# A change to a kernel

A Trainium2 kernel in raw Bass. Each change is traced through the code before it is run; then its result is given, and at the end why.

## The inputs

From the reference program:

~~~python
D_MODEL = 1024
BATCH = 1
SEQ = 512
DEPTH = 2
N_MIXERS = 4
D_FF = 2816
NORM_EPS = 1e-6
N_SUBLAYERS = 3
N_ADA = 3 * N_SUBLAYERS
POOL_WINDOWS = (2, 4, 8, 16)
POOL_GROUP = D_MODEL // len(POOL_WINDOWS)
POOL_MAX_W = max(POOL_WINDOWS)
FOX_HEADS = 16
FOX_HEAD_DIM = D_MODEL // FOX_HEADS
FOX_BLOCK = 128
S5_GROUP = 16
S5_GROUPS = D_MODEL // S5_GROUP
S5_STATE = 64
S5_DT_MIN = 1e-3
S5_DT_MAX = 1e-1
CONV_WIDTH = 3
LAYERS_PER_MIXER = tuple(len(range(m, DEPTH, N_MIXERS)) for m in range(N_MIXERS))
N_BRANCH = 4
BRANCH_WIDTH = 256
MLA_HEADS = 4
MLA_Q_LORA = 384
MLA_KV_LORA = 128
MLA_NOPE = 64
MLA_ROPE = 32
MLA_V = 64
FNET_GROUPS = 4
FNET_GROUP_DIM = 64
DIFF_HEADS = 4
DIFF_HEAD_DIM = 32
HGRN_HEADS = 4
HGRN_KEY_DIM = 64
HGRN_VAL_DIM = 64
HGRN_CHUNK = 64
D_FF_2 = -(-8 * D_MODEL // (3 * 256)) * 256
ROPE_THETA = 10000.0
Q_BLOCK = 128
EPS = 1e-6
IN_TOTAL = sum(IN_WIDTHS)
_drawn_inputs = setup_inputs
def setup_inputs(seed=0):
    out = dict(first_inputs(seed))
    for name, value in second_inputs(seed + 1).items():
        if name != "x":
            out[name + "_2"] = value
    return out
def setup_inputs(seed=0):
    import zlib
    import numpy as np
    out = dict(_drawn_inputs(seed))
    spreads = {}
    factors = {'norm_g': 3.896,
     'pool_scale': 3.194,
     'fox_q_gain': 8.0,
     'fox_k_gain': 8.0,
     'ln_mix_2': 3.004,
     'mla_g_qa_2': 8.0,
     'mla_g_kva_2': 8.0,
     'mla_g_qn_2': 8.0,
     'mla_g_kn_2': 8.0,
     'diff_g_qn_2': 8.0,
     'diff_g_kn_2': 8.0,
     'diff_g_sub_2': 33.15,
     'hgrn_g_on_2': 30.564,
     'ln_ffn_2': 4.047,
     'diff_lk2_2': 3.165}
    for name, (base, spread) in spreads.items():
        noise = np.random.default_rng([zlib.crc32(name.encode()), seed]).standard_normal(out[name].shape)
        drawn = base * np.exp(spread * noise) if base else spread * noise
        out[name] = jnp.asarray(drawn.astype(out[name].dtype))
    for name, factor in factors.items():
        out[name] = (out[name] * factor).astype(out[name].dtype)
    return out
~~~

## The kernel

This version passes the check below. Parts that the changes do not touch are left out, as marked.

~~~python
from contextlib import ExitStack
import numpy as np
import concourse.bass as bass
from concourse import mybir
F32 = mybir.dt.float32
F32R = mybir.dt.float32r
BF16 = mybir.dt.bfloat16
U8 = mybir.dt.uint8
ALU = mybir.AluOpType
ACT = mybir.ActivationFunctionType
AX = mybir.AxisListType
P = 128
S = 512
D = 1024
DC = D // P
FF = 2816
FC = FF // P
TB = S // P
LAYERS = 2
EPS = 1e-6
STAGES = 4
# ... lines 22 to 26 left out
ADA_PER_VEC = DC * (D // ADA_COLS)
ADA_ADDS = [6, 10, 16, 16, 16]
ADA_FIRST_ADDS = [3, 7, 13, 16, 16]
def vec_columns():
    col, at = {}, 0
    for name, n in [("c", 8), ("ada_b", 144), ("norm_g", 48), ("pool_scale", 8), ("ln_mix", 16), ("ln_ffn", 16),
# ... lines 33 to 35 left out
        col[name] = at
        at += n
    return col, at
VEC, NVEC = vec_columns()
CONST = {"ident": 0, "ones": P, "blk64": 2 * P, "blk32": 3 * P, "rot32": 4 * P, "rot96": 5 * P, "mask": 6 * P,
         "dft": 7 * P, "eye32": 9 * P}
NCONST = 9 * P + 32
class Tally:
    def __init__(self):
        self.unit = 0
        self.pair = 0
        self.xchunk = 0
# ... lines 48 to 66 left out
def build(nc, A, out):
    ctx = ExitStack()
    with ctx:
# ... lines 70 to 80 left out
        def at(name, shape, dt, where, extra=0):
            return nc.alloc_sbuf_tensor_at(name, shape, dt, offset=base + off[where] + extra)
# ... lines 83 to 85 left out
        region("work", 2 * FC * CH)
        region("stage", STAGES * WORDS * 4)
        region("w", 4 * WORDS * 4)
        region("ada", 4 * ADA_COLS * 4 + D * 4)
        region("pairs", 6 * CH)
        region("stat", 2 * CH)
        region("small", SLAB - top[0])
# ... lines 93 to 98 stand in the diff
        work_r = at("work_r", [P, 2 * FC * S], F32R, "work")
        stage = at("stage", [P, STAGES * WORDS], F32, "stage")
        w_hi = at("w_hi", [P, 2 * WORDS], F32R, "w")
        w_lo = at("w_lo", [P, 2 * WORDS], F32R, "w", 2 * WORDS * 4)
        third_hi = at("third_hi", [P, WORDS], F32R, "ada")
        third_lo = at("third_lo", [P, WORDS], F32R, "ada", WORDS * 4)
        ada_stage = at("ada_stage", [P, 4 * ADA_COLS], F32, "ada")
        ada_acc = at("ada_acc", [P, D], F32, "ada", 4 * ADA_COLS * 4)
        ada_first_acc = at("ada_first_acc", [P, ADA_FIRST * D], F32, "ada")
        sg = at("sg", [P, 2 * S], F32, "pairs")
        prod = at("prod", [P, 2 * S], F32, "pairs", 2 * CH)
        sq = at("sq", [P, 2 * S], F32, "pairs", 4 * CH)
        ssum = at("ssum", [P, S], F32, "stat")
        rstd = at("rstd", [P, S], F32, "stat", CH)
        small_at = [0]
        def small(name, n, dt=F32):
            t = at(name, [P, n], dt, "small", small_at[0])
# ... lines 116 to 120 left out
        ident, ones, blk64, blk32, rot32, rot96, mask = (
            consts[:, CONST[c]:CONST[c] + P] for c in ("ident", "ones", "blk64", "blk32", "rot32", "rot96", "mask"))
# ... lines 123 to 143 left out
        bank = [ctx.enter_context(nc.psum_tensor(f"bank{i}", [P, S], F32)) for i in range(8)]
# ... lines 145 to 158 left out
        x_written = sem("x_written")
        x_half = sem("x_half")
# ... lines 161 to 187 left out
        out_t = sem("out_t")
        out_copied = sem("out_copied")
        out_stored = sem("out_stored")
# ... lines 191 to 206 left out
        turned = sem("turned")
# ... lines 208 to 258 left out
        def looped(eng, n, body):
            body(0)
            if n > 1:
                with eng.Fori(1, n) as i:
                    body(i)
# ... lines 264 to 330 left out
        def branch_out(e, c):
            first = 4 * ((e + 1) % 2)
# ... lines 333 to 344 left out
        H_Q, H_I, H_F, H_G, H_V, H_K, H_B, H_T, H_SUM, H_OUT = 0, 2, 4, 8, 10, 12, 16, 20, 26, 12
# ... lines 346 to 406 left out
        def h_totals(i, h):
            if h == 1:
                return wk(H_F + i)
            first = H_T * S + 4 * (S - 2 * (S // h))
            return work[:, first + i * (S // h):first + (i + 1) * (S // h)]
        def h_all_totals(h):
            if h == 1:
                return wk(H_F, 4)
            first = H_T * S + 4 * (S - 2 * (S // h))
# ... lines 416 to 466 left out
        def _(sp):
            n = Tally()
            def load(src, rel, i=0, per=STAGES, shape=None):
                u = n.unit + rel
                if not (isinstance(i, int) and i == 0 and u < STAGES):
                    sp.wait_ge(w_hi_ready, per * i + u - STAGES + 1)
                    sp.wait_ge(w_lo_ready, per * i + u - STAGES + 1)
                k, cols = src.shape[0] // P, src.shape[1]
                slot = u % STAGES
                dst = stage[:, slot * WORDS:slot * WORDS + k * cols].rearrange("p (k c) -> p k c", k=k)
                sp.dma_start(dst, src.rearrange("(k p) c -> p k c", p=P)).then_inc(w_loaded[slot], 16)
            def ada_load(m, v, back=0):
                base = n.vec - ADA_FIRST - back
                if not (isinstance(v, int) and (v + base) * ADA_PER_VEC + m < ADA_SLOTS):
                    sp.wait_ge(ada_added, v * ADA_PER_VEC + base * ADA_PER_VEC + m - ADA_SLOTS + 1)
                elif m == 0:
                    sp.wait_ge(mod_ready, ADA_FIRST)
                k, half = m // 2, m % 2
                col = v * D + ((n.vec % 9 - back) * D + half * ADA_COLS)
                rows = A["ada_w"][n.vec // 9, k * P:(k + 1) * P]
                src = rows[:, col:col + ADA_COLS] if isinstance(v, int) else rows[:, bass.ds(col, ADA_COLS)]
                sp.dma_start(ada_slot(m), src).then_inc(ada_loaded[m % ADA_SLOTS], 16)
            def ffn(i):
# ... lines 490 to 505 left out
                if count:
                    step_in(0, False, True)
                    with sp.Fori(1, count) as j:
                        step_in(j, True, True)
                    step_in(count, True, False)
                    with sp.Fori(count + 1, FC // 2) as j:
                        step_in(j, False, False)
                else:
                    looped(sp, FC // 2, lambda j: step_in(j, False, False))
                n.vec += count
                n.unit += 2 * FC
                def step_out(j):
                    for c in range(12):
                        k0, k = DOWN_K[c % 3]
                        col = j * (4 * P) + (c // 3) * P
                        src = w_out[k0 * P:(k0 + k) * P]
                        load(src[:, bass.ds(col, P)] if not isinstance(j, int) else src[:, col:col + P], c, j, 12)
                looped(sp, 2, step_out)
# ... lines 524 to 530 left out
            def branch_load(l, f):
                g = n.merge + f
                if g >= 2:
                    sp.wait_ge(wb_done, g - 1)
                d = f % DC
                src = A["w_branch_2"][l, BRANCHES[f // DC]][:, d * P:(d + 1) * P]
                sp.dma_start(branch_slot(wb_raw, g).rearrange("p (k c) -> p k c", k=2),
                             src.rearrange("(k p) c -> p k c", p=P)).then_inc(wb_loaded[g % 2], 16)
            def load_tables(l):
                sp.wait_ge(x_written, DC * n.norm)
                for src, dst in [(A["dft_seq"][0], wk(FNET_SEQ, 4)), (A["dft_seq"][1], wk(FNET_SEQ + 4, 4)),
# ... lines 542 to 544 left out
                    sp.dma_start(dst, src.rearrange("(k p) c -> p k c", p=P)).then_inc(mix_loaded[l], 16)
                for i in range(2):
                    sp.dma_start(rope_m[i][0:96], A["rope_m"][i]).then_inc(mix_loaded[l], 16)
            def mix(l):
                w = A["w_in_2"][l]
                for rel, (kind, c) in enumerate(MIX_UNITS):
# ... lines 551 to 556 left out
                    elif kind == "gate":
                        load(columns(w, IN_COL["gate"] + BRANCHES[c // DC] * D + c % DC * P), rel)
# ... lines 559 to 562 left out
            def fox():
                w = A["fox_w_in"][0]
                first_col = {"q": 0, "k": D, "v": 2 * D}
                loads([columns(w, 3 * D, 16) if kind == "f" else columns(w, first_col[kind] + c * P)
                       for kind, c in fox_order])
                loads([columns(A["fox_w_o"][0], d * P) for d in range(DC)])
            sp.dma_start(xin.rearrange("p (t c) -> p t c", t=TB),
                         A["x"][0].rearrange("(t p) c -> p t c", p=P)).then_inc(x_loaded, 16)
            for k in range(DC):
                sp.dma_start(ada_first[:, k], A["ada_w"][0, k * P:(k + 1) * P, 0:ADA_FIRST * D]) \
                    .then_inc(ada_first_loaded[k], 16)
            n.vec = ADA_FIRST
            for step in STAGE_ORDER:
                n.norm += step[0] == "norm"
                if step[0] == "ffn":
                    ffn(step[1])
                elif step[0] == "pool":
                    loads([A["pool_w"][0, g] for g in range(4)])
                elif step[0] == "fox":
# ... lines 582 to 588 stand in the diff
            def add_squares():
                if n.norm == N_NORMS:
                    return
                for d in range(DC - 1):
                    e = (DC - 1) * n.norm + d
                    pool.wait_ge(sq_ready, n.xchunk + d + 1)
# ... lines 595 to 601 left out
                n.xchunk += DC
                n.norm += 1
            add_squares()
            for step in STAGE_ORDER:
                if step[0] == "ffn":
                    add_squares()
                elif step[0] == "pool":
                    add_squares()
                elif step[0] == "fox":
                    add_squares()
                elif step[0] == "mix":
                    add_squares()
        @block.scalar
        def _(act):
            n = Tally()
            def convert(rel, i=0, per=STAGES):
                u = n.unit + rel
                if isinstance(i, int) and u + per * i >= TOTAL_UNITS:
                    return
                slot = u % STAGES
                act.wait_ge(w_loaded[slot], 16 * (u // STAGES + 1) + 16 * (per // STAGES) * i)
                if not isinstance(i, int):
                    act.wait_ge(unit_done, per * i + u - 1)
                elif u + per * i >= 2 and u + per * i not in OWN_UNITS:
                    v = u + per * i
                    act.wait_ge(unit_done, v - 2 if OWN_UNITS & {v - 1, v - 2} else v - 1)
                nc.scalar.activation(weights(u, per * i)[0], stage[:, slot * WORDS:(slot + 1) * WORDS],
                                     ACT.Copy).then_inc(w_hi_ready, 1)
            def squares(d, i=0, per=0):
                if n.norm == N_NORMS:
                    return
                e = n.xchunk + d
                last = d + per * i == DC - 1
                if last:
                    nc.scalar.preload_act_table_set("natural_log_exp_and_others")
                if d + per * i >= 2:
                    act.wait_ge(ss_added, (DC - 1) * (n.xchunk // DC) + d + per * i - 1)
                if last:
                    (first, rest), (x_first, x_rest) = halves(sq, d % 2), halves(x, DC - 1)
                    act.wait_ge(x_half, n.norm + 1)
                    nc.scalar.activation(first, x_first, ACT.Square).then_inc(sq_half, 1)
                    act.wait_ge(x_written, per * i + e + 1)
                    nc.scalar.activation(rest, x_rest, ACT.Square).then_inc(sq_ready, 1)
                else:
                    act.wait_ge(x_written, per * i + e + 1)
                    nc.scalar.activation(chunk(sq, d % 2), chunk(x, d + per * i), ACT.Square).then_inc(sq_ready, 1)
                if n.norm in RAW:
                    k = d + per * i
                    nc.scalar.activation(chunk(h_hi, k), chunk(x, k), ACT.Copy, scale=norm_gain(n.norm)[:, k:k + 1]) \
                        .then_inc(raw_hi_ready, 1)
            def norm():
                for half, (r, ss) in enumerate(zip(halves(rstd, 0), RAW_STATS if n.norm in RAW else STATS)):
                    act.wait_ge((stat_half, stat_ready)[half], n.norm + 1)
                    nc.scalar.activation(r, ss, ACT.Ln, scale=1.0 / D, bias=eps[:, 0:1]).then_inc(ln_ready, 1)
                    act.wait_ge(ln_ready, 2 * n.norm + half + 1)
                    nc.scalar.activation(r, r, ACT.Exp, scale=-0.5).then_inc((rstd_half, rstd_ready)[half], 1)
                n.norm += 1
            def shifted(high, k, shift):
# ... lines 660 to 667 left out
                if k == 0:
                    (first, rest), (t_first, t_rest) = halves(high, 0), halves(t, 0)
                    act.wait_ge(t_half, n.norm)
                    nc.scalar.activation(first, t_first, ACT.Identity, bias=bias).then_inc(h_hi_half, 1)
# ... lines 672 to 676 left out
            def normed(shift):
                for k in range(DC):
                    shifted(chunk(h_hi, k), k, shift)
                    if n.norm - 1 in RAW and k == 1:
                        convert(3)
                if n.norm - 1 in RAW:
                    convert(4)
            def ffn(i):
                def step_in(j):
                    for c in range(4):
# ... lines 687 to 689 left out
                        if not raw or c == 3:
                            convert(c + 2, j)
# ... lines 692 to 694 left out
                        elif c % 2 == 0:
# ... lines 696 to 699 left out
                        else:
                            act.wait_ge(prod_ready, 2 * j + p + 1)
                            nc.scalar.activation(chunk(a_hi, 2 * j + c // 2), chunk(prod, p % 2), ACT.Copy) \
                                .then_inc(a_hi_ready, 1)
                looped(act, FC // 2, step_in)
                n.unit += 2 * FC
                n.pair += FC
                def step_out(j):
# ... lines 708 to 719 stand in the diff
            def project(kind, c, dst, rows=P, func=ACT.Copy, next_weights=True):
                rel = MIX_UNIT[kind, c]
                act.wait_ge(unit_done, n.unit + rel + 1)
                nc.scalar.activation(dst[0:rows], bank[(n.z - n.zbase) % 4][0:rows, :], func).then_inc(z_ready, 1)
                n.z += 1
                if next_weights:
                    convert(rel + 2)
            def branch_high(f):
# ... lines 728 to 731 left out
                nc.scalar.activation(branch_slot(wb_hi, g), branch_slot(wb_raw, g), ACT.Copy).then_inc(wb_hi_ready, 1)
            def fill(f):
# ... lines 734 to 738 left out
                elif f:
                    act.wait_ge(merged_ready, n.merge // MERGES * (MERGES - DC) + f - DC)
                nc.scalar.activation(gs[:], bank[6][:], ACT.Tanh, scale=0.5).then_inc(sig_ready, 1)
                convert(rel + 2)
# ... lines 743 to 765 left out
            def split_roped(r, first, last):
                for src, hi, _ in r["splits"][first:last]:
                    n.rot += 1
                    split_high(roped, n.rot, src, hi)
            def attention(at_, fills, late, tail=False):
                heads = at_["heads"]
                mp = len(heads[0]["maps"])
                def exps(h, blocks):
                    for k in blocks:
# ... lines 775 to 777 left out
                        if h >= 2 and k == 0:
                            act.wait_ge(turned, n.turn + 4 * (h - 1))
# ... lines 780 to 783 left out
                def copies(h, kcs):
                    for kc in kcs:
                        t = n.turn + 4 * h + kc
                        act.wait_ge(turned, t + 1)
                        if h >= 2:
                            act.wait_ge(head_done, n.head + h // 2 * 2)
                        nc.scalar.activation(at_["pt"](h, kc)[:], TURNS[t % 2][:], ACT.Copy) \
                            .then_inc(pt_ready[t % 2], 1)
                def output_high(h):
# ... lines 793 to 797 left out
                    nc.scalar.activation(dst, src, ACT.Copy).then_inc(o_hi_ready, 1)
# ... lines 799 to 821 left out
            def output_product(count=DC):
                for d in range(count):
                    if d < count - 1:
                        convert(d + 2)
                    if d == count - 2:
                        convert(d + 3)
                    squares(d)
                n.unit += count
                n.xchunk += DC
            def pool_mixer():
                act.dma_start(wk(POOL_BAND, 3)[:, 0:4 * (2 * P + 16)], A["pool_band"]).then_inc(band_loaded, 16)
                base = (n.norm - 1) * DC
                def turned(k):
                    act.wait_ge(h_turned, k + 1)
                    nc.scalar.activation(wk(POOL_T + k), bank[k % 2][:], ACT.Copy).then_inc(h_turned_copied, 1)
                def high(k):
                    act.wait_ge(pooled, k + 1)
                    nc.scalar.activation(chunk(h_hi, k), bank[2 + k % 2][:], ACT.Copy).then_inc(pooled_hi_ready, 1)
                for k in range(DC):
                    shifted(wk(POOL_H + k), k, shift_of(1))
                    if k >= 1:
                        turned(k - 1)
                    if k >= 2:
                        high(k - 2)
                    if k == 1:
                        convert(1)
                    if k >= 6:
# ... lines 849 to 859 stand in the diff
                def evict(kind, c):
                    rel = fox_unit[kind, c]
                    act.wait_ge(unit_done, n.unit + rel + 1)
                    if kind != "f" and c >= 2:
                        if kind == "v":
                            act.wait_ge(head_done, 2 * c - 2)
# ... lines 866 to 869 left out
                    nc.scalar.activation(dst[0:rows], fox_bank(kind, c)[0:rows, :], ACT.Copy).then_inc(z_ready, 1)
                    if rel:
                        convert(rel + 2)
# ... lines 873 to 882 left out
                def high(kind, c):
# ... lines 884 to 886 left out
                    nc.scalar.activation(fox_high(kind, c), fox_raw(kind, c), ACT.Copy).then_inc(qk_hi_ready, 1)
                def turned_v(c):
                    act.wait_ge(v_turned, c + 1)
                    nc.scalar.activation(fox_raw("v", c), fox_bank("v", c)[:], ACT.Copy).then_inc(v_ready, 1)
# ... lines 891 to 900 left out
                def copies(c):
                    if c:
                        act.wait_ge(head_done, 2 * c)
                    for r in range(2):
                        act.wait_ge(fox_turned, 5 * c + r + 1)
                        nc.scalar.activation(fox_pt(0, r), fox_turns(0, r), ACT.Copy).then_inc(fox_pt_act, 1)
                    act.wait_ge(fox_turned, 5 * c + 5)
                    nc.scalar.activation(ex(2), bank[2][:], ACT.Copy).then_inc(fox_pt_act, 1)
                def split_out(c):
                    act.wait_ge(head_done, 2 * c + 2)
                    nc.scalar.activation(chunk(o_hi, c), bank[7][:], ACT.Copy).then_inc(o_hi_ready, 1)
                convert(2)
# ... lines 913 to 957 left out
            def parts(dsts):
                for dst in dsts:
                    rows, cols = dst.shape
                    act.wait_ge(part_done, n.part + 1)
                    nc.scalar.activation(dst, bank[(n.z - n.zbase) % 4][0:rows, 0:cols], ACT.Copy) \
# ... lines 963 to 965 left out
            def splits(srcs, e):
                for c, src in enumerate(srcs):
                    nc.scalar.activation(branch_out(e, c)[0], src, ACT.Copy).then_inc(split_hi, 1)
                n.split += len(srcs)
            def recurrence(p):
                base = n.level // len(LEVELS)
                f = H_PASS[p]
                def keys(e):
# ... lines 974 to 979 left out
                    for half in range(2):
                        nc.scalar.activation(hv(h_turns(e), LEVELS[e])[:, :, half],
                                             hv(wk(H_K + 2 * half + p), LEVELS[e])[:, :, half], ACT.Copy)                             .then_inc(hkeys_ready, 1)
# ... lines 983 to 987 left out
                for e in range(MASKED, len(LEVELS)):
# ... lines 989 to 991 left out
                    for hp in range(2):
# ... lines 993 to 995 left out
                        if h < P:
                            own = h_own(p, hp)
                            got = bank[2 * (e % 3) + hp][:].rearrange("p (b c) -> p b c", b=TB)
                            for i in range(P // h):
                                rows, cols = slice(i * h, (i + 1) * h), slice((i ^ 1) * h, ((i ^ 1) + 1) * h)
                                nc.scalar.activation(own[rows, :, cols], got[rows, :, cols], ACT.Copy) \
                                    .then_inc(hcopied, 1)
                        else:
                            for c in range(TB):
                                run = c * P // h ^ 1
                                nc.scalar.activation(h_chunk(p, hp, c)[:, run * h:(run + 1) * h], h_bank(e, hp, c),
                                                     ACT.Copy).then_inc(hcopied, 1)
# ... lines 1008 to 1010 left out
                nc.scalar.activation(wk(H_OUT + p), bank[4][:], ACT.Copy).then_inc(hout_copied, 1)
            def mix(l):
# ... lines 1013 to 1036 left out
                for h in range(4):
                    ins = nc.scalar.activation(wk(MLA_K + h)[64:96], kr, ACT.Copy)
# ... lines 1039 to 1080 left out
                def merged_high(d):
                    act.wait_ge(merged_ready, (MERGES - DC) * (l + 1) - DC + d + 1)
                    nc.scalar.activation(chunk(m_hi, d), wk(MERGED + d), ACT.Copy, scale=0.5).then_inc(m_hi_ready, 1)
# ... lines 1084 to 1098 left out
            for d in range(DC):
                act.wait_ge(x_in_t, d + 1)
                if d == DC - 1:
                    (first, rest), (t_first, t_rest) = halves(x, d), halves(bank[d % 4], 0)
                    nc.scalar.activation(first, t_first, ACT.Copy).then_inc(x_half, 1)
                    nc.scalar.activation(rest, t_rest, ACT.Copy).then_inc(x_written, 1)
                else:
                    nc.scalar.activation(chunk(x, d), bank[d % 4][:], ACT.Copy).then_inc(x_written, 1)
                if d:
                    squares(d - 1)
            squares(DC - 1)
            convert(0)
            convert(1)
            n.xchunk += DC
            for step in STAGE_ORDER:
                if step[0] == "norm":
                    if step[1] in RAW:
                        convert(2)
                    norm()
                    if step[1] != 1:
                        normed(shift_of(step[1]))
                elif step[0] == "ffn":
                    ffn(step[1])
                elif step[0] == "pool":
                    pool_mixer()
                elif step[0] == "fox":
# ... lines 1125 to 1133 stand in the diff
            chain = [0]
            def link(ins):
                chain[0] += 1
                ins.then_inc(dve_chain, 1)
                dve.wait_ge(dve_chain, chain[0])
            def convert(rel, i=0, per=STAGES):
                u = n.unit + rel
                if isinstance(i, int) and u + per * i >= TOTAL_UNITS:
                    return
                slot = u % STAGES
                hi, lo = weights(u, per * i)
                dve.wait_ge(w_hi_ready, per * i + u + 1)
                nc.vector.tensor_tensor(lo, stage[:, slot * WORDS:(slot + 1) * WORDS], hi.bitcast(F32),
                                        ALU.subtract).then_inc(w_lo_ready, 1)
            def ada_add(m, v=0):
                u = (n.vec - ADA_FIRST) * ADA_PER_VEC + m
                k, half = m // 2, m % 2
                dve.wait_ge(ada_loaded[m % ADA_SLOTS], 16 * (u // ADA_SLOTS + 1) + v * (ADA_PER_VEC // ADA_SLOTS) * 16)
                acc = ada_acc[:, half * ADA_COLS:(half + 1) * ADA_COLS]
# ... lines 1153 to 1177 left out
            def norm(s):
# ... lines 1179 to 1189 left out
                if s in RAW:
# ... lines 1191 to 1193 left out
                    convert(2)
                def low(k):
                    if s == 1:
                        if k >= 2:
                            pool_low(k - 2)
                        if k == 1:
                            convert(1)
                        return
                    e = n.norm * DC + k
                    if k == 0:
                        for half, (lo, t, hi) in enumerate(zip(halves(h_lo, 0), halves(buf, 0), halves(h_hi, 0))):
                            dve.wait_ge((h_hi_half, h_hi_ready)[half], (n.norm, e)[half] + 1)
# ... lines 1206 to 1213 left out
                for k in range(DC):
                    if k >= 2:
                        dve.wait_ge(h_hi_ready if s == 1 else h_ready, n.norm * DC + k - 1)
                    if k == 0:
                        for half, (t, xk, r) in enumerate(zip(halves(buf, 0), halves(x, 0), halves(rstd, 0))):
                            dve.wait_ge((rstd_half, rstd_ready)[half], n.norm + 1)
                            nc.vector.scalar_tensor_tensor(t, xk, g[:, 0:1], r, ALU.mult, ALU.mult) \
                                .then_inc((t_half, t_ready)[half], 1)
# ... lines 1222 to 1226 left out
                    if s in RAW and k == 3:
                        convert(3)
# ... lines 1229 to 1235 left out
                if s in RAW:
                    convert(4)
# ... lines 1238 to 1256 left out
            def coefficients(s):
                if s < 6:
                    v = (s // 3) * 9 + (s % 3) * 3 + 2
                    dve.wait_ge(mod_ready, v + 1)
                    half = 0.5 if s % 3 != 1 else 1.0
                    link(nc.vector.tensor_scalar(coef[:], mod[:, v * DC:(v + 1) * DC], 1.0, half, ALU.add, ALU.mult))
                else:
                    link(nc.vector.memset(coef[:], 1.0))
            def residual(d, y, i=0, per=0):
                cd = coef[:, d + per * i:d + per * i + 1]
                if d + per * i == DC - 1:
                    for half, (xd, yd) in enumerate(zip(halves(x, DC - 1), (y[:, 0:S // 2], y[:, S // 2:S]))):
                        nc.vector.scalar_tensor_tensor(xd, yd, cd, xd, ALU.mult, ALU.add) \
                            .then_inc((x_half, x_written)[half], 1)
                else:
                    nc.vector.scalar_tensor_tensor(chunk(x, d + per * i), y, cd, chunk(x, d + per * i),
                                                   ALU.mult, ALU.add).then_inc(x_written, 1)
# ... lines 1274 to 1371 left out
            def squares(items):
                for it in items:
                    for a in range(len(it["srcs"])):
                        square(it, a)
# ... lines 1376 to 1467 left out
                ins = nc.vector.tensor_tensor(r["turned"][i][0:r["rows"]], bank[n.rot % 4][0:r["rows"], :], r["sin"],
                                              ALU.mult)
# ... lines 1470 to 1684 left out
            def fox(s):
# ... lines 1686 to 1706 left out
                def maxima(c, first, last):
                    for i, ((b, r), scored, _) in enumerate(FOX_READS):
                        if first <= i < last:
# ... lines 1710 to 1791 left out
            link(nc.vector.tensor_copy(ident_bf[:], ident))
            link(nc.vector.tensor_copy(hmask[:], wk(40, 2)))
            link(nc.vector.memset(negident_r[:].bitcast(F32), 0.0))
            for r in (0, 32, 64, 96):
                link(nc.vector.tensor_scalar(negident_r[r:r + 16, :], ident[r:r + 16, r:r + 16], -1.0, None, ALU.mult))
# ... lines 1797 to 1799 left out
            first = lbw[:, 4:8].rearrange("p (a c) -> p a c", a=2)
            second = lbw[:, 8:12].rearrange("p (a c) -> p a c", a=2)
            link(nc.vector.tensor_tensor(big, logits[:, :, 0], logits[:, :, 1], ALU.max))
            link(nc.vector.tensor_tensor(first, logits[:, :, 0], big, ALU.subtract))
# ... lines 1804 to 1818 left out
            convert(0)
            convert(1)
# ... lines 1821 to 1826 left out
            for step in STAGE_ORDER:
                if step[0] == "norm":
                    norm(step[1])
                elif step[0] == "ffn":
                    ffn(step[1], step[2])
                elif step[0] == "pool":
                    pool_mixer(step[1])
                elif step[0] == "fox":
# ... lines 1835 to 1845 stand in the diff
            def products(dst, rel, ks, hi, lo, first, last, i=0, per=STAGES, cols=P, col=0, more=False, done=None):
                u = n.unit + rel
                high, low = weights(u, per * i)
                pe.wait_ge(w_lo_ready, per * i + u + 1)
                for a, k in enumerate(ks):
                    at_ = a * cols + col
                    wh, wl = high[:, at_:at_ + P], low[:, at_:at_ + P]
                    nc.tensor.matmul(dst, wh, chunk(hi, k), start=first and a == 0, stop=False)
# ... lines 1854 to 1859 left out
            def first_pair(dsts, cols=(P, P)):
                u = n.unit
                pe.wait_ge(w_lo_ready, u + 2)
                for k in range(DC):
                    pe.wait_ge(h_ready, (n.norm - 1) * DC + k + 1)
                    for a, dst in enumerate(dsts):
                        high, low = weights(u + a, 0)
                        wh, wl = (t[:, k * cols[a]:k * cols[a] + P] for t in (high, low))
# ... lines 1868 to 1872 left out
            def column_sums(acc, count):
                for j in range(4):
                    rows = slice(32 * j, 32 * j + 32)
# ... lines 1876 to 1885 left out
            def norm_sums(sums):
                n.xchunk += DC
# ... lines 1888 to 1892 left out
                for half, (ss, last) in enumerate(zip(sums, halves(sq, (DC - 1) % 2))):
                    pe.wait_ge((sq_half, sq_ready)[half], (n.norm + 1, n.xchunk)[half])
                    nc.tensor.matmul(ss, ones, last, start=False, stop=True).then_inc((stat_half, stat_ready)[half], 1)
# ... lines 1896 to 1917 left out
            def ffn(i):
# ... lines 1919 to 1940 left out
                if count:
                    looped(pe, count, lambda j: step_in(j, True))
                    with pe.Fori(count, FC // 2) as j:
                        step_in(j, False)
                else:
                    looped(pe, FC // 2, lambda j: step_in(j, False))
                n.vec += count
                n.unit += 2 * FC
                n.pair += FC
                def step_out(j):
                    for c in range(12):
                        k0, k = DOWN_K[c % 3]
                        d = c // 3
                        if not (isinstance(j, int) and j == 0 and d < 2) and c % 3 == 0:
# ... lines 1955 to 1962 stand in the diff
                    pe.wait_ge(z_ready, n.z - 3 if at_ >= 4 else n.zbase)
                if at_ == 3:
                    pe.wait_ge(o_ready, n.opair)
                n.z += 1
                return bank[at_ % 4]
            def project(kind, c, cols=P):
                products(free_bank()[:], MIX_UNIT[kind, c], range(DC), h_hi, h_lo, True, True, cols=cols)
# ... lines 1970 to 1974 left out
            def branch(l, f):
# ... lines 1976 to 1980 left out
                elif f % DC == 0:
# ... lines 1982 to 2009 left out
            def attention(at_, l, fills, tail=False):
# ... lines 2011 to 2014 left out
                def term(h, k, t):
# ... lines 2016 to 2022 left out
                    elif t == 1:
# ... lines 2024 to 2034 left out
                def turn(h, kc):
# ... lines 2036 to 2038 left out
                    for b in range(TB):
                        ins = nc.tensor.transpose(TURNS[t % 2][:, b * P:(b + 1) * P],
                                                  at_["p"](h, 0)[:, b * S + kc * P:b * S + (kc + 1) * P], ident)
                    ins.then_inc(turned, 1)
# ... lines 2043 to 2090 left out
            def output_product(hi, lo, ready, count):
                for d in range(DC):
                    if d >= 2:
                        pe.wait_ge(x_written, n.xchunk + d - 1)
# ... lines 2095 to 2101 left out
            def pool_mixer():
# ... lines 2103 to 2125 left out
                def group(g):
                    pe.wait_ge(h_ready, base + 2 * g + 2)
                    for m in range(2):
                        d = 2 * g + m
                        if d >= 4:
                            pe.wait_ge(x_written, n.xchunk + d - 3)
# ... lines 2132 to 2316 left out
            def fox():
# ... lines 2318 to 2332 left out
                def turn_v(c):
                    pe.wait_ge(z_ready, fox_unit["v", c] + 1)
                    for t in range(TB):
                        ins = nc.tensor.transpose(fox_bank("v", c)[:, t * P:(t + 1) * P],
                                                  fox_raw("v", c)[:, t * P:(t + 1) * P], ident)
                    ins.then_inc(v_turned, 1)
                def scores(c):
                    pe.wait_ge(qk_ready, 4 + 2 * c)
                    def term(b, r, t):
                        dst, width = fox_scores(b, r), (b + 1) * P
                        at_ = slice(r * 64, r * 64 + 64)
# ... lines 2344 to 2347 left out
                        elif t == 1:
                            nc.tensor.matmul(dst, q_hi, k_lo, start=False, stop=False)
                        elif t == 2:
                            nc.tensor.matmul(dst, q_lo, k_hi, start=False, stop=False)
                        elif t == 3:
# ... lines 2353 to 2365 left out
                def turns(c):
                    pe.wait_ge(p_scaled, 8 * c + 8)
                    for kcs in ((0,), (1, 3), (2,)):
                        for r in range(2):
                            for kc in kcs:
                                for b in range(kc, TB):
                                    p = wk(FOX_P + 4 * r + b)[:, kc * P:(kc + 1) * P]
                                    ins = nc.tensor.transpose(fox_turns(kc, r)[:, (b - kc) * P:(b - kc + 1) * P], p,
                                                              ident)
                            if kcs != (2,) or r:
                                ins.then_inc(fox_turned, 1)
                def weigh(c):
# ... lines 2378 to 2380 left out
                    for kc in (0, 1, 3, 2):
                        for r in range(2):
                            if kc == 1:
                                pe.wait_ge(fox_pt_dve, 2 * c + r + 1)
                            elif kc != 3:
                                pe.wait_ge(fox_pt_act, 3 * c + (3 if kc else r + 1))
                            rows = slice(r * 64, r * 64 + 64)
# ... lines 2388 to 2439 left out
                for d in range(2, DC):
                    if d >= 4:
                        pe.wait_ge(x_written, n.xchunk + d - 1)
# ... lines 2443 to 2446 left out
            for d in range(DC):
                if d >= 4:
                    pe.wait_ge(x_written, d - 3)
                for t in range(TB):
                    ins = nc.tensor.transpose(bank[d % 4][:, t * P:(t + 1) * P],
                                              xin[:, t * D + d * P:t * D + (d + 1) * P], ident)
# ... lines 2453 to 2458 left out
            for step in STAGE_ORDER:
# ... lines 2460 to 2466 left out
                        first_modulation()
                elif step[0] == "ffn":
                    ffn(step[1])
                elif step[0] == "pool":
                    pool_mixer()
                elif step[0] == "fox":
# ... lines 2473 to 2489 stand in the diff
        for kind in ("ffn0", ("pool", "fox")[l], "ffn1"):
            s = 3 * l + ("ffn0", None, "ffn1").index(kind if kind.startswith("ffn") else None)
            order.append(("norm", s))
            order.append(("ffn", 2 * l + int(kind[3]), s) if kind.startswith("ffn") else (kind, s))
    for l in range(LAYERS):
# ... lines 2495 to 2505 left out
FIRST_FILLS = (MLA_FILL, DIFF_FILL, H_FILL, MERGES)
H_PASS, H_UPDATES, H_KEYS, H_COPIES = (17, 20), 32, 14, 28
UNITS_OF = {"norm": 0, "ffn": 2 * FC + 3 * DC, "pool": 4, "fox": 33, "mix": len(MIX_UNITS)}
STAGE_ORDER = stage_order()
OWN_UNITS = set()
# ... lines 2511 to 2516 stand in the diff
def vec_table(inp):
    t = np.zeros((NVEC, P), np.float32)
    def put(name, a):
        a = np.asarray(a)
        t[VEC[name]:VEC[name] + a.shape[0], :a.shape[1]] = a
# ... lines 2522 to 2538 left out
def constants():
# ... lines 2540 to 2543 left out
    put("ident", np.eye(P))
# ... lines 2545 to 2547 left out
    first = (i % 32) < 16
    rot = -1.0 * ((i[:, None] == i[None] + 16) & first[None]) + ((i[:, None] == i[None] - 16) & ~first[None])
# ... lines 2550 to 2577 left out
def kernel(**inputs):
# ... lines 2579 to 2587 left out
    out = nc.dram_tensor("out_x", (1, S, D), F32, kind="ExternalOutput").ap()
# ... lines 2589 to 2591 left out
~~~

## The check

Each version is built for the chip and then run in the instruction-level simulator with its race detector on. The run must end, and the outputs must be finite and agree with the reference within bounds. A version can fail by a data race, a semaphore race, a deadlock, NaN or inf, wrong values, a read of memory that it has not written, or a refusal by the build. The simulator fills memory that was never written with NaN and refuses most reads of bytes that still belong to an earlier tile.

## Change 1, to the kernel above

~~~diff
--- before.py
+++ after.py
@@ -93,6 +93,7 @@
         x = at("x_t", [P, DC * S], F32, "x")
         h_hi = at("h_hi", [P, DC * S], F32R, "h")
         h_lo = at("h_lo", [P, DC * S], F32R, "h", DC * CH)
+        x_out = at("x_out", [P, TB * D], F32, "h").rearrange("p (t c) -> p t c", t=TB)
         a_hi = at("a_hi", [P, FC * S], F32R, "work")
         a_lo = at("a_lo", [P, FC * S], F32R, "work", FC * CH)
         work = at("work", [P, 2 * FC * S], F32, "work")
@@ -582,7 +583,7 @@
                     fox()
                 elif step[0] == "mix":
                     mix(step[1])
-            sp.wait_ge(out_stored, 16 * TB)
+            sp.wait_ge(out_stored, 16 * 3)
         @block.gpsimd
         def _(pool):
             n = Tally()
@@ -708,12 +709,30 @@
                     for c in range(12):
                         if not (j == 1 and c == 11) or n.unit + 25 in OWN_UNITS:
                             convert(c + 2, j, 12)
+                        if c % 3 == 1 and i == LAST_FFN and 4 * j + c // 3:
+                            copy_out(4 * j + c // 3 - 1)
                         if c % 3 == 2:
                             squares(c // 3, j, 4)
                 for j in range(2):
                     step_out(j)
                 n.unit += 3 * DC
                 n.xchunk += DC
+            def copy_out(d):
+                def store(first, chunks):
+                    cols = slice(first * P, (first + chunks) * P)
+                    act.dma_start(out[0].rearrange("(t p) c -> p t c", p=P)[:, :, cols], x_out[:, :, cols]) \
+                        .then_inc(out_stored, 16)
+                turned = bank[d % 4][:].rearrange("p (t c) -> p t c", t=TB)
+                for half in range(2 if d == DC - 1 else 1):
+                    t = slice(2 * half, 2 * half + 2) if d == DC - 1 else slice(0, TB)
+                    act.wait_ge(out_t, d + half + 1)
+                    nc.scalar.activation(x_out[:, t, d * P:(d + 1) * P], turned[:, t], ACT.Copy).then_inc(out_copied, 1)
+                if d in (3, DC - 2):
+                    act.wait_ge(out_copied, d + 1)
+                    store(*((0, 4) if d == 3 else (4, 3)))
+                if d == DC - 1:
+                    act.wait_ge(out_copied, d + 2)
+                    store(d, 1)
             def split_high(ready, count, src, hi):
                 act.wait_ge(ready, count)
                 nc.scalar.activation(hi, src, ACT.Copy).then_inc(qk_hi_ready, 1)
@@ -849,11 +868,15 @@
                         convert(k - 4)
                 turned(DC - 1)
                 high(DC - 2)
+                squares(0)
+                squares(1)
                 high(DC - 1)
-                for d in range(DC):
-                    if d in (4, 6):
-                        convert(2 + d // 2)
+                squares(2)
+                squares(3)
+                convert(4)
+                for d in range(4, DC):
                     squares(d)
+                convert(5)
                 n.unit += 4
                 n.xchunk += DC
             def fox():
@@ -1125,9 +1148,7 @@
                     fox()
                 elif step[0] == "mix":
                     mix(step[1])
-            for t in range(TB):
-                act.wait_ge(out_copied, 2 * t + 2)
-                act.dma_start(out[0, t * P:(t + 1) * P, :], work[:, t * D:(t + 1) * D]).then_inc(out_stored, 16)
+            copy_out(DC - 1)
         @block.vector
         def _(dve):
             n = Tally()
@@ -1835,11 +1856,6 @@
                     fox(step[1])
                 elif step[0] == "mix":
                     mix(step[1], step[2])
-            for t in range(TB):
-                for g in range(2):
-                    dve.wait_ge(out_t, 2 * t + g + 1)
-                    nc.vector.tensor_copy(work[:, t * D + g * S:t * D + (g + 1) * S],
-                                          bank[(2 * t + g) % 4][:]).then_inc(out_copied, 1)
         @block.tensor
         def _(pe):
             n = Tally()
@@ -1955,8 +1971,26 @@
                             pe.wait_ge(x_written, n.xchunk + 4 * j + d - 1)
                         pe.wait_ge(a_ready, n.pair - FC + k0 + k)
                         products(Y[d % 2][:], c, range(k0, k0 + k), a_hi, a_lo, c % 3 == 0, c % 3 == 2, j, 12)
-                looped(pe, 2, step_out)
+                        if i == LAST_FFN and c % 3 == 0 and 4 * j + d:
+                            turn_out(4 * j + d - 1)
+                if i == LAST_FFN:
+                    for j in range(2):
+                        step_out(j)
+                else:
+                    looped(pe, 2, step_out)
                 n.unit += 3 * DC
+            def turn_out(d):
+                if d >= 4:
+                    pe.wait_ge(out_copied, d - 3)
+                for t in range(TB):
+                    if t % 2 == 0 and d == DC - 1:
+                        pe.wait_ge(*((x_written, n.xchunk + DC) if t else (x_half, N_NORMS + 1)))
+                    elif t == 0:
+                        pe.wait_ge(x_written, n.xchunk + d + 1)
+                    ins = nc.tensor.transpose(bank[d % 4][:, t * P:(t + 1) * P],
+                                              x[:, d * S + t * P:d * S + (t + 1) * P], ident)
+                    if t == TB - 1 or d == DC - 1 and t == 1:
+                        ins.then_inc(out_t, 1)
             def free_bank():
                 at_ = n.z - n.zbase
                 if n.z:
@@ -2473,17 +2507,7 @@
                     fox()
                 elif step[0] == "mix":
                     mix(step[1])
-            n.xchunk += DC
-            pe.wait_ge(x_written, n.xchunk)
-            for t in range(TB):
-                for g in range(2):
-                    if 2 * t + g >= 4:
-                        pe.wait_ge(out_copied, 2 * t + g - 3)
-                    for d in range(4):
-                        c = 4 * g + d
-                        ins = nc.tensor.transpose(bank[(2 * t + g) % 4][:, d * P:(d + 1) * P],
-                                                  x[:, c * S + t * P:c * S + (t + 1) * P], ident)
-                    ins.then_inc(out_t, 1)
+            turn_out(DC - 1)
 def stage_order():
     order = []
     for l in range(LAYERS):
@@ -2511,6 +2535,7 @@
 for at_, step_ in enumerate(STAGE_ORDER):
     if step_[0] in ("fox", "mix") or step_[0] == "ffn" and step_[1] >= 2:
         OWN_UNITS.add(sum(UNITS_OF[s_[0]] for s_ in STAGE_ORDER[:at_]) + 1)
+LAST_FFN = 2 * LAYERS + LAYERS - 1
 N_NORMS = sum(s[0] == "norm" for s in STAGE_ORDER)
 RAW = (6, 7, 8, 9)
 TOTAL_UNITS = sum(UNITS_OF[s[0]] for s in STAGE_ORDER)
~~~

### Trace

1. Hunks in diff order.
- `x_out` is a new F32 view [P, 4, 1024] at region "h".
- sync's last wait becomes 48 on `out_stored`.
- Scalar `step_out` calls `copy_out`, which reads `bank[d % 4]`, writes `x_out`, waits on `out_t` and increments `out_copied` and `out_stored`.
- Scalar `pool_mixer` reorders `high`, `squares` and `convert`.
- The scalar tail becomes `copy_out(DC - 1)`.
- The vector tail copies are removed.
- PE `step_out` calls `turn_out` and is unrolled for the last ffn. `turn_out` reads `x`, writes banks 0 to 3 and increments `out_t`.
- The PE tail becomes `turn_out(DC - 1)`.
- `LAST_FFN` = 2*2+2-1 = 5.

2. `x_out` bytes. TB*D*4 = 16384 bytes. `h_lo` starts at DC*CH, and a chunk is 512 fp32 = 2048 bytes, so `x_out` covers exactly `h_hi`. Does a live reader of `h_hi` remain when `copy_out(0)` writes? The last readers on PE are the `step_in` products of ffn 5. `turn_out(0)` follows them on PE, and the Trainium skill's TensorE page says matmuls start and complete in program order, so `out_t` = 1 is after those reads. Vector reads of `h_hi` for `h_lo` precede `h_ready`, which PE awaited. Scalar's own raw write in `squares` is skipped by `if n.norm == N_NORMS: return`, because ten `norm()` calls have made n.norm 10. Closed.

3. Which ffn is 5? The first half gives `2 * l + int(kind[3])` = 0 to 3. The entries of the second half are in left-out lines; two layers give 4 and 5, consistent with `LAST_FFN`.

4. PE waits. `norm_sums` adds 8 to n.xchunk, giving 80 after ten norms; the removed tail added 8 more and waited for 88. `turn_out(0)` waits 81, a middle `turn_out(4)` waits 85, and the last chunk's second half waits 88. The first half waits `x_half` >= 11: one increment from the initial load and one per residual stage, ten of them, gives 11. Closed by `(x_half, x_written)[half]` in `residual`.

5. Banks for d = 0 to 3 carry no free wait. x_written 81 requires residual 0, which needs products over all of a, hence the `step_in` evictions. For d = 4 the wait is out_copied >= 1, so copy 0 has left bank 0; for d = 7 it is >= 4, so copy 3 has left bank 3. The assignment of `Y` is in left-out lines, so a clash there cannot be decided.

6. Is there a cycle between scalar and PE? At g = 1, PE does unit 3, then `turn_out(0)`, then unit 4. Scalar at c = 4 does convert(6), whose wait is at most for units through 4 of the stage, then `copy_out(0)` waiting out_t 1. PE reached that before unit 4. At g = 5, `turn_out(4)` needs copy 0, which scalar issued at g = 1. At g = 7, `turn_out(6)` needs copy 2, issued at g = 3. No cycle here. The unrolled PE loop passes integer j = 0, 1, and the waits `n.xchunk + 4 * j + d - 1` keep their values.

7. Store counts. Copies 0 to 6 bring `out_copied` to 7; the two halves of d = 7 bring it to 9. The waits are 4 at d = 3, 7 at d = 6 and 9 at d = 7. The stores cover chunks 0-3, 4-6 and 7: three increments of 16, matching 48. All 1024 columns are written. The self-wait on `out_copied` puts each DMA after the scalar writes have completed.

8. Output values. `x_out[:, t, d*P:(d+1)*P]` takes the transpose of x chunk d, token block t, and the store maps `"(t p) c -> p t c"`. The layout is right. The transposes use F32 `ident`, like the transposes of `xin`.

9. Pool reorder. Scalar now waits for x chunks 0 and 1 before `high(7)`. If vector did its last pooling low part before residual 0, there would be a cycle; if vector did convert(5) before residual 7, the new place of scalar's convert(5) after `squares(7)` would make another. Vector's `pool_mixer` is left out, so neither order is visible. No verdict rests on this. convert(4) still follows squares(3).

10. Last chunk, d = 7, bank 3. PE writes t = 0 and 1 into columns 0-255, and `if t == TB - 1 or d == DC - 1 and t == 1` raises out_t to 8. PE then awaits x_written 88, and writes columns 256-511 of the same bank. Scalar with half = 0 waits `out_t` >= `d + half + 1` = 8 and reads `turned[:, 0:2]`, columns 0-255 of bank 3 on all 128 partitions. Does anything hold PE's t = 2 until that read ends? Its only wait is on vector's `x_written`; the `out_copied` wait stood before t = 0 and asked only for 4. Does anything hold scalar until t = 3 ends? Only half 1 waits for 9. Neither order exists.

11. Does disjointness of columns help? The Trainium skill's PSUM page says two engines on one bank and 32-partition quadrant at the same time collide, a TensorE write with a ScalarE read included, even at disjoint columns, and that reads then mostly return wrong data. The bank here is 2 KiB with 512 fp32 columns, so both halves share it, in all four quadrants.

12. Is overlap likely in time? x_written 88 comes from the vector half-chunk operation issued right behind the one that raised x_half, while PE does t = 0 and 1 after x_half. So t = 2 can start about when scalar receives out_t 8. A copy of 256 columns takes over 200 ns at 1.2 GHz, so an overlap is expected. Elsewhere the kernel signals whole banks: the initial load waits x_in_t for all of chunk 7 before its two half copies, and `turns` withholds the signal for bank 2 until both r are done.

13. Removed blocks. Vector's `out_t` waits go with its copies into `work`; no remaining reader uses those. The new scalar operands, PSUM source and fp32 SBUF destination, are legal.

14. Weighing. The counts, the aliasing and the stores hold. The printed fault is the unordered scalar read and PE write in bank 3 during the last chunk, open on every schedule. The pool reorder is a lesser, unseen hang risk. The forecast is a PSUM bank conflict; the main doubt is whether the detector judges by bank or by bytes.

Verdict before the run: it fails with a data race (chance of passing: 40 in 100).

### Result

The version failed with a data race.

~~~text
PsumBankConflict: PSUM bank conflict (core 0): Activation READ(bank3) and the earlier PE WRITE(bank3) both use PSUM bank 3, partitions 0-31, and nothing orders them: the earlier instruction is PE instruction #15762 and engine Activation is only synchronized with PE instructions through #15760.
Prior Instruction I-23453 :  PE Matmult out=[dt.float32@bank3_set+384:[[512, 128], [1, 128]]] in=[dt.float32@consts_71_set:[[1184, 128], [1, 128]], dt.float32@x_t_49_set+3968:[[4096, 128], [1, 128]]] start_tensor_calc=True stop_tensor_calc=True is_transpose=True tile_size=(128, 128) tile_position=(0, 0)  update:S[out_t]++1
Current Instruction I-6222 : ACT Activation wait:S[out_t]>=8 out=[dt.float32@x_out_52_set+896:[[4096, 128], [1024, 2], [1, 128]]] in=[dt.float32@bank3_set:[[512, 128], [1, 256]], 0, 1, 0] func=ActivationFunctionType.Copy  update:S[out_copied]++1
~~~

## Trying a fix

Step 10 found this. The message's Activation waits `out_t` >= 8 and reads bank 3 columns 0-255; PE #15762 writes bank 3 at +384, t = 3, while 8 covers PE only through #15760, t = 1. The halves need separate banks; bank 0 is free once `out_copied` reaches 5.

~~~diff
--- before.py
+++ after.py
@@ -723,6 +723,6 @@
                     act.dma_start(out[0].rearrange("(t p) c -> p t c", p=P)[:, :, cols], x_out[:, :, cols]) \
                         .then_inc(out_stored, 16)
-                turned = bank[d % 4][:].rearrange("p (t c) -> p t c", t=TB)
                 for half in range(2 if d == DC - 1 else 1):
+                    turned = bank[(d + half) % 4][:].rearrange("p (t c) -> p t c", t=TB)
                     t = slice(2 * half, 2 * half + 2) if d == DC - 1 else slice(0, TB)
                     act.wait_ge(out_t, d + half + 1)
@@ -1982,5 +1982,5 @@
             def turn_out(d):
                 if d >= 4:
-                    pe.wait_ge(out_copied, d - 3)
+                    pe.wait_ge(out_copied, d - 2 if d == DC - 1 else d - 3)
                 for t in range(TB):
                     if t % 2 == 0 and d == DC - 1:
@@ -1988,5 +1988,6 @@
                     elif t == 0:
                         pe.wait_ge(x_written, n.xchunk + d + 1)
-                    ins = nc.tensor.transpose(bank[d % 4][:, t * P:(t + 1) * P],
+                    turned_bank = bank[(d + int(d == DC - 1 and t >= 2)) % 4]
+                    ins = nc.tensor.transpose(turned_bank[:, t * P:(t + 1) * P],
                                               x[:, d * S + t * P:d * S + (t + 1) * P], ident)
                     if t == TB - 1 or d == DC - 1 and t == 1:
~~~

PE now puts t = 2 and 3 of the last chunk into bank 0 while scalar reads bank 3, and scalar's second half reads bank 0 after `out_t` reaches 9. The new wait for `out_copied` >= 5 covers copy 4, which scalar issues at g = 5, so it adds no cycle. All counts of increments stay. The remaining risk is a hidden fault in the final stores or in the output values; the layout arithmetic of steps 7 and 8 makes a pass likely. Chance of passing: 91 in 100.

The patched version passed the check.

The run confirms that bank 0 for t = 2 and 3, with `out_copied` >= 5 before them, passes this check; a run on a chip was not made. The patch cures the fault and keeps the half-by-half handover. It orders slightly more than is needed: PE's transposes of chunk 7 now wait for copy 4 instead of copy 3, those of t = 0 and 1 included, although only t = 2 and 3 need it.

## Why change 1 failed

The rule that decides the case goes by bank and 32-partition quadrant, and it comes from the Trainium skill's PSUM page: a TensorE write and a ScalarE read need an order, different banks or different quadrants, even at disjoint columns. Here both use all four quadrants, so only an order or another bank helps. Before the change, PE raised `out_t` only after all four transposes into a bank, and waited on `out_copied` before it used a bank again.

A chip would be harmed too when the accesses overlap: the page reports `PSUM_COLLISION` and mostly wrong read data (this kernel on a chip: not run).

The trace in hindsight. The forecast was right. Step 10 decided it, and step 11 supplied the bank rule; both hold.

The doubt in step 14, "whether the detector judges by bank or by bytes", is settled: the message objects although the columns are disjoint. Step 9's pool reorder rested on left-out lines; the patched version keeps that reorder and passes, so it was no fault for this check. Step 5 left the assignment of `Y` open; it too is unchanged in the patched version. Step 12's timing estimate was not tested: the message reports a missing order, not a measured overlap.

To carry over. When a change signals a PSUM bank half by half between TensorE and another engine, check that the writer's second half is ordered against the reader's first half, or lies in another bank or other 32-partition quadrants. Disjoint columns do not separate them.
